# A change to a kernel

A Trainium2 kernel in raw Bass. Each change is traced through the code before it is run; then its result is given, and at the end why.

## The inputs

From the reference program:

~~~python
D_MODEL = 2048
BATCH = 1
SEQ = 512
DEPTH = 2
DEC_BATCH = 1
DEC_SEQ = 64
PAST_LEN = 256
CHUNK = 64
D_MIX = D_MODEL
HEAD_DIM = 128
D_LRU = D_MIX // 2
LRU_BLOCKS = 8
LRU_BLOCK = D_LRU // LRU_BLOCKS
CONV_W = 4
LRU_C = 8.0
D_BAND = D_MIX // 4
N_BAND_HEADS = D_BAND // HEAD_DIM
BAND_PAST_CHUNKS = 8
BAND_PAST = BAND_PAST_CHUNKS * CHUNK
REL_CLIP = 256
D_DSA = D_MIX - D_LRU - D_BAND
N_DSA_HEADS = D_DSA // HEAD_DIM
N_IDX_HEADS = 16
IDX_DIM = 64
TOPK_MAX = 256
Q_BLOCK = 128
ROPE_THETA = 500000.0
ROPE_FRAC = 4
EPS = 1e-6
NEG = -1e30
SPLITS = (D_LRU, D_LRU, D_BAND, D_BAND, D_BAND, D_BAND, D_DSA, D_DSA, D_DSA, D_DSA,
          N_IDX_HEADS * IDX_DIM, IDX_DIM, N_IDX_HEADS)
D_IN = sum(SPLITS)
kernel_name = 'hybrid_streaming_encoder_step'
_drawn_inputs = setup_inputs
def setup_inputs(seed: int = 0) -> dict:
    key = jax.random.key(seed)
    ks = jax.random.split(key, 32)
    f32 = jnp.float32
    def nrm(k, shape, s):
        return jax.random.normal(k, shape, f32) * s
    band_rows = min(BAND_PAST, PAST_LEN)
    return {
        'x_prompt': nrm(ks[0], (BATCH, SEQ, D_MODEL), 1.0),
        'x_sample': nrm(ks[1], (DEC_BATCH, DEC_SEQ, D_MODEL), 1.0),
        'c_prompt': nrm(ks[2], (BATCH, D_MODEL), 1.0),
        'c_sample': nrm(ks[3], (DEC_BATCH, D_MODEL), 1.0),
        'state_conv': nrm(ks[4], (DEPTH, DEC_BATCH, CONV_W - 1, D_LRU), 1.0),
        'state_lru': nrm(ks[5], (DEPTH, DEC_BATCH, D_LRU), 0.5),
        'cache_band_k': nrm(ks[6], (DEPTH, DEC_BATCH, band_rows, N_BAND_HEADS, HEAD_DIM), 1.0),
        'cache_band_v': nrm(ks[7], (DEPTH, DEC_BATCH, band_rows, N_BAND_HEADS, HEAD_DIM), 1.0),
        'cache_dsa_k': nrm(ks[8], (DEPTH, DEC_BATCH, PAST_LEN, N_DSA_HEADS, HEAD_DIM), 1.0),
        'cache_dsa_v': nrm(ks[9], (DEPTH, DEC_BATCH, PAST_LEN, N_DSA_HEADS, HEAD_DIM), 1.0),
        'cache_dsa_idx_k': nrm(ks[10], (DEPTH, DEC_BATCH, PAST_LEN, IDX_DIM), 1.0),
        'g_norm': 1.0 + nrm(ks[11], (DEPTH, D_MODEL), 0.02),
        'w_ada': nrm(ks[12], (DEPTH, D_MODEL, 3 * D_MODEL), 0.5 * D_MODEL ** -0.5),
        'b_ada': nrm(ks[13], (DEPTH, 3 * D_MODEL), 0.02),
        'w_in': nrm(ks[14], (DEPTH, D_MODEL, D_IN), D_MODEL ** -0.5),
        'conv_w': nrm(ks[15], (DEPTH, CONV_W, D_LRU), CONV_W ** -0.5),
        'conv_b': nrm(ks[16], (DEPTH, D_LRU), 0.02),
        'w_rg': nrm(ks[17], (DEPTH, LRU_BLOCKS, LRU_BLOCK, LRU_BLOCK), LRU_BLOCK ** -0.5),
        'b_rg': nrm(ks[18], (DEPTH, D_LRU), 0.02),
        'w_ig': nrm(ks[19], (DEPTH, LRU_BLOCKS, LRU_BLOCK, LRU_BLOCK), LRU_BLOCK ** -0.5),
        'b_ig': nrm(ks[20], (DEPTH, D_LRU), 0.02),
        'lru_lambda': jax.random.uniform(ks[21], (DEPTH, D_LRU), f32, 4.3, 9.0),
        'rel_bias': nrm(ks[22], (DEPTH, N_BAND_HEADS, 2 * REL_CLIP + 1), 0.5),
        'g_branch': 1.0 + nrm(ks[23], (DEPTH, D_MIX), 0.02),
        'w_out': nrm(ks[24], (DEPTH, D_MIX, D_MODEL), D_MIX ** -0.5),
        'g_final': 1.0 + nrm(ks[25], (D_MODEL,), 0.02),
    }
def setup_inputs(seed=0):
    import zlib
    import numpy as np
    out = dict(_drawn_inputs(seed))
    spreads = {}
    factors = {'b_rg': 8.0, 'b_ig': 7.882, 'g_branch': 6.601, 'g_final': 2.725}
    for name, (base, spread) in spreads.items():
        noise = np.random.default_rng([zlib.crc32(name.encode()), seed]).standard_normal(out[name].shape)
        drawn = base * np.exp(spread * noise) if base else spread * noise
        out[name] = __import__('jax').numpy.asarray(drawn.astype(out[name].dtype))
    for name, factor in factors.items():
        out[name] = (out[name] * factor).astype(out[name].dtype)
    return out
~~~

## The kernel

This version passes the check below. Parts that the changes do not touch are left out, as marked.

~~~python
from contextlib import ExitStack
import concourse.bass as bass
import numpy as np
from concourse import mybir
F32 = mybir.dt.float32
F32R = mybir.dt.float32r
BF16 = mybir.dt.bfloat16
ALU = mybir.AluOpType
ACT = mybir.ActivationFunctionType
AX = mybir.AxisListType
P = 128
D_MODEL, SEQ, DEC, PAST, DEPTH = 2048, 512, 64, 256, 2
KT = D_MODEL // P
T = SEQ + DEC
HALF = T // 2
D_LRU, HEADS, HD = 1024, 4, 128
G = D_LRU // P
IDX_HEADS, IDX_DIM, TOPK, TOPK_S = 16, 64, 128, 80
CHUNK, CONV_W, EPS, NEG, TAKEN = 64, 4, 1e-6, -1e30, -3e38
REL = 256
D_IN = 7248
SCALE = float(HD) ** -0.5
IDX_SCALE = float(IDX_DIM) ** -0.5 * float(IDX_HEADS) ** -0.5
ROPE_THETA = 500000.0
KI = 0
QI = 1
LRU = QI + 8
HEAD = LRU + 2 * G
OUT = HEAD + 8 * 4
TILES = OUT + KT
RING = 4
KC = 4
CHUNKS = TILES * 4
USES = ((TILES + 1) // 2, TILES // 2)
COL_KI = 7168
COLS = {"qi": 6144, "xa": 0, "za": 1024}
ADA = 3 * KT
NEW_K = SEQ + PAST
KEYS = NEW_K + DEC
NS = PAST + DEC
W = SEQ + 3 + DEC + 1
S0 = SEQ + 3
WH = W // 2
ACC = {1: 0, 2: 256, 3: 640, 4: 1152}
SEL = {0: 0, 1: 128, 2: 384, 3: 768, 4: 1280}
NK = {0: 128, 1: 256, 2: 384, 3: 512, 4: NS}
NQ = {0: P, 1: P, 2: P, 3: P, 4: DEC}
V1 = {"b_ada": 0, "g_norm": 48, "conv_w": 64, "conv_b": 96, "b_rg": 104, "b_ig": 112, "lam": 120}
V2 = {"g_branch": 0, "state_lru": 16, "state_conv": 24}
V0 = {"c_prompt": 0, "c_sample": 16, "g_final": 32}
def head_col(h, part):
    return 2048 + (h // HEADS) * 2048 + part * 512 + (h % HEADS) * P
def build(nc, inp, out, scratch):
    with ExitStack() as ctx:
        def sb(name, shape, dt=F32):
            return ctx.enter_context(nc.sbuf_tensor(name, shape, dt))
        started = []
        start = {}
        def sem(name, at=0):
            start[name] = at
            s = ctx.enter_context(nc.semaphore(name))
            if at:
                started.append((s, at))
            return s
        xy = sb("xy", [P, KT, T])
        act_hi = sb("act_hi", [P, KT, T], F32R)
        act_lo = sb("act_lo", [P, KT, T], F32R)
        raw = sb("raw", [P, RING, KC, P])
        w_hi = sb("w_hi", [P, RING, KC, P], F32R)
        w_lo = sb("w_lo", [P, RING, KC, P], F32R)
        work = sb("work", [P, 8192])
        lbf = sb("lb", [P, 3 * 584])
        rope = sb("rope", [P, 2, T])
        ki_t = sb("ki_t", [P, KEYS])
# ... lines 75 to 82 left out
        sq = sb("sq", [P, T])
        sqb = sb("sqb", [P, 3, T])
        sqx = sqb[:, 0, :]
        ident = sb("ident", [P, P])
        ones = sb("ones", [P, P])
        swap_i = sb("swap_i", [P, P])
# ... lines 89 to 91 left out
        vec0 = sb("vec0", [P, 48])
        sc = sb("sc", [P, KT, 2])
        mod = sb("mod", [P, ADA, 2])
        hg = sb("hg", [P, KT])
        hb = sb("hb", [P, 2, G])
        sp_ = sb("sp", [P, 6, G])
# ... lines 98 to 103 left out
        def cut(n):
            nonlocal at
            at += n
            return work[:, at - n:at]
        q_t = [cut(T) for _ in range(2)]
        k_t = [cut(KEYS) for _ in range(2)]
        s_sb = [cut(512) for _ in range(2)]
        v_t = cut(T)
        qi_rot = v_t
        ck = cut(2 * P).rearrange("p (b n) -> p b n", b=2)
        cv = cut(2 * P).rearrange("p (b n) -> p b n", b=2)
        bias = cut(512)
        first = at
        p_t = [cut(512) for _ in range(2)]
        v_tok = cut(5 * P).rearrange("p (b n) -> p b n", b=5)
        k_tok = cut(5 * P).rearrange("p (b n) -> p b n", b=5)
        lb = [work[:, first + n * 584:first + (n + 1) * 584] for n in range(2)] \
            + [lbf[:, n * 584:(n + 1) * 584] for n in range(3)] \
            + [work[:, first + 2 * 584:first + 3 * 584]]
        vrow = lb[4][:, 0:2 * P].rearrange("p (a n) -> p a n", a=2)
        d_rot = lb[3]
        ada_w = work[:, :].rearrange("p (s k n) -> p s k n", s=4, k=KT)
        x_row = work[:, :].rearrange("p (s n) -> p s n", s=4)
        x_old = [work[:, n * T:(n + 1) * T] for n in range(4)]
        y_row = [work[:, 2048 + 2048 * j:4096 + 2048 * j] for j in range(2)]
        h_f = [lb[0][:, 0:T], lb[1][:, 0:T]]
        r_x = lb[2][:, 0:T]
        r_b = [lb[2 + j][:, 0:T] for j in range(3)]
        z_t = qi_raw
        proj = [ctx.enter_context(nc.psum_tensor(f"proj{b}", [P, 2, 512], F32)) for b in range(2)]
        misc = ctx.enter_context(nc.psum_tensor("misc", [P, 4, 512], F32))
        s_ps = [misc[:, 0, :], misc[:, 1, :]]
        t_ps = misc[:, 2, :]
        o_ps = misc[:, 3, :]
        const_in = sem("const_in")
        x_in = [sem(f"x_in{s}") for s in range(4)]
        xt_made = sem("xt_made")
        xt_read = sem("xt_read")
        x_kept = sem("x_kept")
        x_whole = sem("x_whole")
        c_row_made = sem("c_row_made")
        c_ready = sem("c_ready")
        vec_in = sem("vec_in")
        vec_made = sem("vec_made")
        vec_ready = sem("vec_ready")
        ada_in = [sem(f"ada_in{s}") for s in range(4)]
        ada_used = sem("ada_used")
        mod_ready = sem("mod_ready")
        ss_made = sem("ss_made")
        ms_ready = sem("ms_ready")
        r_ready = sem("r_ready")
        norm_x = sem("norm_x")
        pad_ready = sem("pad_ready")
        h_split = sem("h_split")
        h_ready = sem("h_ready")
        raw_in = [sem(f"raw_in{s}") for s in range(RING)]
        hi_ready = sem("hi_ready")
        lo_ready = sem("lo_ready", RING)
        chunks_used = sem("chunks_used", RING)
        bank_free = [sem(f"bank_free{b}", 1) for b in range(2)]
        evac = sem("evac")
        swapped = sem("swapped")
        roped = sem("roped")
        rope_in = sem("rope_in")
        ci_in = sem("ci_in")
        ki_ready = sem("ki_ready")
        s_made = sem("s_made")
        s_read = sem("s_read", 1)
        idx_made = sem("idx_made", 1)
# ... lines 173 to 213 left out
        def hold(eng, s, value):
            eng.wait_ge(s, value + start[s.name])
            eng.sem_inc(ticks, 1)
        def chunk_no(l, t, c):
            return l * CHUNKS + t * 4 + c
        def tile_made(eng, l, t):
            hold(eng, chunks_used, chunk_no(l, t, 4))
        block = ctx.enter_context(nc.Block())
        def wide(ps, n=HALF):
            return ps[:, :, 0:n]
        def halves(ap):
            return ap.rearrange("p (a n) -> p a n", a=2)
        def q_cols(b):
            return slice(b * P, b * P + NQ[b])
        def key_cols(b):
            return slice(0, NK[b]) if b < 4 else slice(SEQ, KEYS)
        PARTS = ((0, SEQ, 0), (SEQ, T, 1))
        T_EV = 3 + 8 * 8
        SQ_U = 32
        TOK = 32 * 16
        CONSTS = 8
        @block.sync
        def _(sp):
            for s, n in started:
                sp.sem_inc(s, n)
            for dst, src in (
                (ident[:, :], inp["ident"]), (swap_i[:, :], inp["swap_i"]), (swap_d[:, :], inp["swap_d"]),
                (ones[:, :], inp["ones"]),
                (vrow[0:16, 0, :], inp["c_prompt"].rearrange("a (r p) -> (a r) p", p=P)),
                (vrow[16:32, 0, :], inp["c_sample"].rearrange("a (r p) -> (a r) p", p=P)),
                (vrow[32:48, 0, :], inp["g_final"].rearrange("(r p) -> r p", p=P)),
                (lbf[0:8, 0:384], inp["rel_bias"].rearrange("l h n -> (l h) n")[:, 129:513]),
            ):
                sp.dma_start(dst, src).then_inc(const_in, 16)
# ... lines 248 to 252 left out
            sp.wait_ge(rel_rows, 1)
            sp.dma_start(scratch["rows"], lbf[0:8, 0:640]).then_inc(rel_out, 16)
            sp.wait_ge(rel_out, 16)
            sp.dma_start(scratch["windows"], bass.AP(scratch["rows"].tensor, 0, [[640, 8], [1, P], [1, 512]]))\
                .then_inc(rel_out, 16)
            sp.wait_ge(rel_out, 32)
            sp.dma_start(scratch["windows"][:, 0:CHUNK, 0:CHUNK], inp["blocked"]).then_inc(rel_out, 16)
            sp.wait_ge(x_whole, 1)
            sp.dma_start(scratch["x_keep"][0], xy[:, :, :]).then_inc(x_kept, 16)
            sp.wait_ge(rel_out, 48)
            with sp.Fori(0, DEPTH) as l:
                hold(sp, vec_made, l + 1)
                hold(sp, x_whole, l + 1)
                for n, (name, row, rows) in enumerate((
                    ("b_ada", V1["b_ada"], ADA), ("g_norm", V1["g_norm"], KT),
                    ("conv_w", V1["conv_w"], 4 * G), ("conv_b", V1["conv_b"], G),
                    ("b_rg", V1["b_rg"], G), ("b_ig", V1["b_ig"], G), ("lru_lambda", V1["lam"], G),
                    ("g_branch", V2["g_branch"], KT), ("state_lru", V2["state_lru"], G),
                    ("state_conv", V2["state_conv"], 3 * G),
                )):
                    src = inp[name][l]
                    src = {1: lambda a: a.rearrange("(r p) -> r p", p=P),
                           2: lambda a: a.rearrange("a (r p) -> (a r) p", p=P),
                           3: lambda a: a.rearrange("a b (r p) -> (a b r) p", p=P)}[len(src.shape)](src)
                    sp.dma_start(vrow[row:row + rows, int(n > 6), :], src).then_inc(vec_in, 16)
                hold(sp, tok_out, l * TOK)
                w_ada = inp["w_ada"][l].rearrange("(k p) n -> p k n", p=P)
                for s in range(4):
                    sp.dma_start(ada_w[:, s], w_ada[:, :, s * P:(s + 1) * P]).then_inc(ada_in[s], 16)
                with sp.Fori(1, ADA // 4) as j:
                    for s in range(4):
                        hold(sp, ada_used, l * ADA + j * 4 + (s - 3))
                        sp.dma_start(ada_w[:, s], w_ada[:, :, bass.ds(j * 512 + s * P, P)])\
                            .then_inc(ada_in[s], 16)
                sp.dma_start(rope[:, :, :], inp["rope_i"]).then_inc(rope_in, 16)
                sp.dma_start(ci[:, :, :], inp["cache_dsa_idx_k"][l, 0].rearrange("(b p) n -> p b n", p=P))\
                    .then_inc(ci_in, 16)
                w_in = inp["w_in"][l].rearrange("(k p) n -> p k n", p=P)
                w_out = inp["w_out"][l].rearrange("(k p) n -> p k n", p=P)
                def load(w, t, col, width=P):
                    for c in range(4):
                        hold(sp, lo_ready, chunk_no(l, t, c) + 1 - RING)
                        sp.dma_start(raw[:, c, :, 0:width],
                                     w[:, c * KC:(c + 1) * KC, bass.ds(col, width)]).then_inc(raw_in[c], 16)
                load(w_in, KI, COL_KI, 80)
                with sp.Fori(0, 8) as q:
                    load(w_in, QI + q, COLS["qi"] + q * P)
                with sp.Fori(0, G) as g:
                    load(w_in, LRU + 2 * g, COLS["xa"] + g * P)
                    hold(sp, gates_made, l * G + g)
                    sp.dma_start(w_rg[:, :], inp["w_rg"][l, g]).then_inc(gate_w_in, 16)
                    sp.dma_start(w_ig[:, :], inp["w_ig"][l, g]).then_inc(gate_w_in, 16)
                    load(w_in, LRU + 1 + 2 * g, COLS["za"] + g * P)
                def load_head_extras(h, values):
                    kind = "band" if h < HEADS else "dsa"
                    if values:
                        hold(sp, o_made, (l * 8 + h) * 5)
                    else:
                        hold(sp, y_neg, (l * 8 + h) * 5)
                        if h < HEADS:
                            sp.dma_start(bias, scratch["windows"][l * HEADS + h]).then_inc(bias_in, 16)
                    src = inp[f"cache_{kind}_{'v' if values else 'k'}"][l, 0, :, h % HEADS, :]
                    sp.dma_start(cv if values else ck, src.rearrange("(b p) n -> p b n", p=P))\
                        .then_inc(cv_in if values else ck_in, 16)
                for h in range(8):
# ... lines 318 to 324 left out
                    if h > 0:
                        load_head_extras(h - 1, True)
                    load(w_in, HEAD + 4 * h + 3, head_col(h, 3))
                load_head_extras(7, False)
                load(w_out, OUT, 0)
                load_head_extras(7, True)
                hold(sp, o_made, (l + 1) * 40)
                for s in range(4):
                    sp.dma_start(x_old[s], scratch["x_keep"][l, :, s]).then_inc(old_in[s], 16)
                for j in range(1, 4):
                    load(w_out, OUT + j, j * P)
                with sp.Fori(1, 4) as jj:
                    for s in range(4):
                        hold(sp, x_new, l * KT + 4 * jj + (s - 3))
# ... lines 339 to 352 left out
        def _(pool):
            def split(l, t, width=P):
                for c in range(4):
                    pool.wait_ge(hi_ready, chunk_no(l, t, c) + 1)
                    pool.tensor_tensor(w_lo[:, c, :, 0:width], raw[:, c, :, 0:width],
                                       w_hi[:, c, :, 0:width].bitcast(F32), ALU.subtract)\
                        .then_inc(lo_ready, 1)
            with pool.Fori(0, DEPTH) as l:
                split(l, KI, 80)
                with pool.Fori(1, TILES) as t:
                    split(l, t)
        @block.tensor
        def _(pe):
            pe.wait_ge(const_in, CONSTS * 16)
            pe.transpose(proj[0][:, 0, 0:48], vrow[0:48, 0, :], ident[0:48, 0:48]).then_inc(vec_made, 1)
            for b in range(5):
                n = P if b < 4 else DEC
                pe.wait_ge(x_in[b % 4], 16 * (b // 4 + 1))
                for k4 in range(4):
                    e = 4 * b + k4
                    if e >= 4:
                        pe.wait_ge(xt_read, e - 3)
                    for k in range(4):
                        m = pe.transpose(misc[:, e % 4, k * P:k * P + n],
                                         x_row[0:n, b % 4, (4 * k4 + k) * P:(4 * k4 + k + 1) * P],
                                         ident[0:n, 0:n])
                    m.then_inc(xt_made, 1)
            def sum_squares(ps, src):
                for half in range(2):
                    m = pe.matmul(ps[:, half, 0:HALF], ones[:, :], src[:, half * HALF:(half + 1) * HALF],
                                  start=True, stop=True)
                m.then_inc(ss_made, 1)
            with pe.Fori(0, DEPTH) as l:
                hold(pe, vec_in, (l + 1) * 160)
                hold(pe, x_whole, l + 1)
                pe.transpose(t_ps[:, 0:P], vrow[:, 0, :], ident[:, :])
                pe.transpose(o_ps[:, 0:48], vrow[0:48, 1, :], ident[0:48, 0:48]).then_inc(vec_made, 1)
                hold(pe, bank_free[0], l * USES[0])
                sum_squares(proj[0], sqx)
                pe.wait_ge(c_ready, 1)
                with pe.Fori(0, ADA // 4) as j:
                    for s in range(4):
                        hold(pe, ada_in[s], (l * (ADA // 4) + j + 1) * 16)
                        for k in range(KT):
                            m = pe.matmul(s_ps[0][:, bass.ds(j * 8 + 2 * s, 2)], ada_w[:, s, k, :],
                                          sc[:, k, :], start=(k == 0), stop=(k == KT - 1))
                        m.then_inc(ada_used, 1)
                def chunks(t, b, use, cs, width=P, acts=None):
                    for c in cs:
                        if c == 0:
                            pe.wait_ge(bank_free[b], l * USES[b] + use + 1)
                        if acts is not None:
                            pe.wait_ge(h_ready, l * 2 * KT + acts + (c + 1) * KC)
                        pe.wait_ge(lo_ready, chunk_no(l, t, c) + 1 + RING)
                        for kk in range(KC):
                            k = c * KC + kk
                            for half in range(2):
                                cols = slice(half * HALF, (half + 1) * HALF)
                                dst = proj[b][0:width, half, 0:HALF]
                                pe.matmul(dst, w_hi[:, c, kk, 0:width], act_hi[:, k, cols],
                                          start=(k == 0), stop=False)
                                pe.matmul(dst, w_hi[:, c, kk, 0:width], act_lo[:, k, cols],
                                          start=False, stop=False)
                            for half in range(2):
                                cols = slice(half * HALF, (half + 1) * HALF)
                                m = pe.matmul(proj[b][0:width, half, 0:HALF], w_lo[:, c, kk, 0:width],
                                              act_hi[:, k, cols], start=False, stop=(k == KT - 1))
                        m.then_inc(chunks_used, 1)
                def swap(t_evac, b, perm, src, n, keys=None):
                    hold(pe, evac, l * OUT + t_evac + 1)
                    for half in range(2):
                        if src is not None:
                            m = pe.matmul(proj[b][0:n, half, 0:HALF], perm,
                                          src[0:n, half * HALF:(half + 1) * HALF], start=True, stop=True)
                        else:
                            a, z = ((0, HALF), (HALF, SEQ))[half]
                            m = pe.matmul(proj[b][0:n, half, 0:z - a], perm, keys[0:n, a:z],
                                          start=True, stop=True)
                    if src is None:
                        m = pe.matmul(proj[b][0:n, 1, SEQ - HALF:HALF], perm, keys[0:n, NEW_K:KEYS],
                                      start=True, stop=True, skip_group_check=True)
                    m.then_inc(swapped, 1)
                def t_event(e):
                    hold(pe, t_read, l * T_EV + e)
                def scores(q, first=False):
                    hold(pe, roped, l * 17 + q + 2)
                    for e, (b, hh) in enumerate((b, hh) for b in (1, 2, 3, 4) for hh in range(2)):
                        hold(pe, idx_read, l * 64 + (8 * q + e - 1 if not first or e > 1 else 0))
                        rows = slice(64 * hh, 64 * hh + 64)
                        pe.matmul(s_ps[e % 2][0:NQ[b], 0:NK[b]], qi_rot[rows, q_cols(b)],
                                  ki_t[rows, key_cols(b)], start=True, stop=True).then_inc(idx_made, 1)
                chunks(KI, 0, 0, range(4), 80, acts=0)
                chunks(QI, 1, 0, (0, 1))
# ... lines 446 to 448 left out
                for b in range(2):
                    m = pe.transpose(t_ps[0:64, b * P:(b + 1) * P], ci[:, b, :], ident[:, :])
                m.then_inc(t_made, 1)
                chunks(QI, 1, 0, (2, 3))
                hold(pe, roped, l * 17 + 1)
                t_event(1)
                for b in range(5):
                    m = pe.transpose(t_ps[0:NQ[b], b * 80:b * 80 + 80], qi_raw[0:80, q_cols(b)],
                                     ident[0:80, 0:80])
                m.then_inc(t_made, 1)
                def query_tile(q, b, use, first=False):
                    chunks(QI + q, b, use, (0, 1))
                    swap(QI - 1 + q, 1 - b, swap_i[:, :], qi_raw, P)
                    chunks(QI + q, b, use, (2, 3))
                    if first:
                        hold(pe, ki_ready, l + 1)
                    scores(q - 1, first)
                query_tile(1, 0, 1, True)
                with pe.Fori(0, 3) as it:
                    query_tile(2 * it + 2, 1, it + 1)
                    query_tile(2 * it + 3, 0, it + 2)
                def recurrent_block(g, first=False):
# ... lines 471 to 482 left out
                    for n, w in enumerate((w_rg, w_ig)):
                        for half in range(2):
                            m = pe.matmul(misc[:, 2 * n + half, 0:WH], w[:, :],
                                          lb[1][:, half * WH:(half + 1) * WH], start=True, stop=True)
                    m.then_inc(gates_made, 1)
                recurrent_block(0, True)
                with pe.Fori(1, G) as g:
                    recurrent_block(g)
                def head_side(h, s):
                    q, k, e0 = q_t[h % 2], k_t[h % 2], 3 + 8 * h
                    def score(b):
                        if b < 2:
                            hold(pe, s_read, l * 40 + 5 * h)
                        else:
                            hold(pe, s_read, l * 40 + 5 * h + b - 1)
                        pe.matmul(s_ps[b % 2][0:NQ[b], 0:NK[b]], q[:, q_cols(b)], k[:, key_cols(b)],
                                  start=True, stop=True).then_inc(s_made, 1)
                    def turn(b, e):
                        t_event(e0 + e)
                        hold(pe, p_ready, l * 40 + 5 * h + b + 1)
                        for j in range(0, NK[b], P):
                            n = min(P, NK[b] - j)
                            m = pe.transpose(t_ps[0:n, j:j + NQ[b]], s_sb[b % 2][0:NQ[b], j:j + n],
                                             ident[0:NQ[b], 0:NQ[b]])
                        m.then_inc(t_made, 1)
# ... lines 508 to 564 left out
                for h in range(9):
                    for s in range(8):
# ... lines 567 to 577 left out
                        elif s == 6:
                            hold(pe, stat_ready, l + 1)
                            pe.transpose(t_ps[0:64, 0:P], stat[:, :, :].rearrange("p a g -> p (a g)"),
                                         ident[:, :]).then_inc(t_made, 1)
                        if HEADS <= h < 8 and s in (2, 4):
                            part = s // 2 - 1
# ... lines 584 to 589 left out
                def out_tile(j, b, use, first=False):
                    chunks(OUT + j, b, use, range(4), acts=KT if first else None)
# ... lines 592 to 611 left out
        def _(act):
            act.wait_ge(c_row_made, 1)
            act.activation(sq[:, 0:32], vec0[:, 0:32], ACT.Tanh, scale=0.5).then_inc(c_row_made, 1)
            def square(u, src, ready, value):
                hold(act, ready, value)
                hold(act, sq_used, u)
                act.activation(sq[:, :], src, ACT.Square).then_inc(sq_made, 1)
# ... lines 619 to 621 left out
            with act.Fori(0, DEPTH) as l:
# ... lines 623 to 627 left out
                def root(r, n):
                    hold(act, ms_ready, l * 4 + n + 1)
                    act.activation(r, r, ACT.Sqrt).then_inc(r_ready, 1)
                def upper(t, cs, width=P):
                    for c in cs:
                        hold(act, raw_in[c], (l * TILES + t + 1) * 16)
                        hold(act, chunks_used, chunk_no(l, t, c) + 1 - RING)
                        act.activation(w_hi[:, c, :, 0:width], raw[:, c, :, 0:width], ACT.Copy)\
                            .then_inc(hi_ready, 1)
# ... lines 637 to 649 left out
                def take(t, b, pairs, free):
                    for dst, src in pairs:
                        act.activation(dst, src, ACT.Copy)
                    act.drain().then_inc(evac, 1)
                    if free:
                        act.drain().then_inc(bank_free[b], 1)
                def t_take(e, pairs):
                    hold(act, t_made, l * T_EV + e + 1)
                    for dst, src in pairs:
                        act.activation(dst, src, ACT.Copy)
                    act.drain().then_inc(t_read, 1)
# ... lines 661 to 678 left out
                def take_query(q, b):
                    tile_made(act, l, QI + q)
                    hold(act, roped, l * 17 + q + 1)
                    take(QI + q, b, [(halves(qi_raw[:, :]), wide(proj[b]))], False)
                take_query(0, 1)
                def relus(q, first=False):
                    for e, (b, hh) in enumerate((b, hh) for b in (1, 2, 3, 4) for hh in range(2)):
                        hold(act, idx_made, l * 64 + 8 * q + e + 1)
                        hold(act, relu_used, l * 64 + (8 * q + e - 1 if not first or e > 1 else 0))
                        act.activation(s_sb[e % 2][0:NQ[b], 0:NK[b]], s_ps[e % 2][0:NQ[b], 0:NK[b]],
                                       ACT.Relu, scale=IDX_SCALE).then_inc(idx_read, 1)
                def query_tile(q, b, first=False):
                    upper(QI + 1 + q, range(4))
                    take_query(q, b)
                    relus(q - 1, first)
# ... lines 694 to 697 left out
                def take_input(g):
                    tile_made(act, l, LRU + 2 * g)
                    hold(act, conv_ready, l * G + g)
                    hold(act, pad_ready, l + 1)
                    take(LRU, 1, [(lb[0][:, 3:3 + HALF], proj[1][:, 0, 0:HALF]),
                                  (lb[0][:, 3 + HALF:3 + SEQ], proj[1][:, 1, 0:SEQ - HALF]),
                                  (lb[0][:, S0 + 3:S0 + 3 + DEC], proj[1][:, 1, SEQ - HALF:HALF])], True)
                def take_gate_path(t, b, n):
                    tile_made(act, l, t)
                    hold(act, zs_ready, l * 16 + n)
                    act.activation(halves(z_t[:, :]), wide(proj[b]), ACT.Tanh, scale=0.5)
                    act.drain().then_inc(evac, 1)
# ... lines 710 to 724 left out
                def square_states(g):
                    hold(act, hs_ready, l * G + g + 1)
                    hold(act, sq_used, KT + l * SQ_U + g)
                    act.activation(sq[:, 0:SEQ], lb[4][:, 0:SEQ], ACT.Square)
                    act.activation(sq[:, SEQ:T], lb[4][:, S0:S0 + DEC], ACT.Square)
                    act.drain().then_inc(sq_made, 1)
# ... lines 731 to 749 left out
                    def exp(b):
                        hold(act, y_neg, l * 40 + 5 * h + b + 1)
                        x = s_sb[b % 2][0:NQ[b], 0:NK[b]]
                        act.activation(x, x, ACT.Exp, scale=-1.0, bias=nmx[0:NQ[b], b % 2:b % 2 + 1],
                                       accum_out=rsum[0:NQ[b], b % 2:b % 2 + 1])
                        act.drain().then_inc(exp_made, 1)
                    def take_turned(b, e):
                        hold(act, o_made, l * 40 + 5 * h + max(b - 1, 0))
                        if b < 4:
                            t_take(e0 + e, [(p_t[b % 2][:, 0:NK[b]], t_ps[:, 0:NK[b]])])
                        else:
                            t_take(e0 + e, [
                                (p_t[0][:, 0:2 * P].rearrange("p (b n) -> p b n", b=2)[:, :, 0:DEC],
                                 t_ps[:, 0:2 * P].rearrange("p (b n) -> p b n", b=2)[:, :, 0:DEC]),
                                (p_t[0][0:DEC, 2 * P:2 * P + DEC], t_ps[0:DEC, 2 * P:2 * P + DEC])])
                    def give(name, dst, tile):
                        act.dma_start(dst, tile).then_inc(tok_out, 16)
# ... lines 767 to 852 left out
                def out_tile(j, last=False):
                    if not last:
                        upper(OUT + 1 + j, range(4))
                    square(KT + l * SQ_U + KT + j, xy[:, j, :] if isinstance(j, int)
                           else xy[:, bass.ds(j, 1), :].rearrange("p a n -> p (a n)"),
                           x_new, l * KT + j + 1)
                    act.dma_start(scratch["x_keep"][l + 1, :, j], xy[:, j, :] if isinstance(j, int)
                                  else xy[:, bass.ds(j, 1), :].rearrange("p a n -> p (a n)"))\
                        .then_inc(x_kept, 16)
                with act.Fori(0, KT - 1) as j:
                    out_tile(j)
                out_tile(KT - 1, True)
            act.wait_ge(ms_ready, DEPTH * 4 + 1)
            act.activation(r_x, r_x, ACT.Sqrt).then_inc(r_ready, 1)
# ... lines 867 to 876 left out
        def _(dve):
            def tt(o, a, b, op):
                return dve.tensor_tensor(o, a, b, op)
            def stt(o, a, s, b, op0, op1):
                return dve.scalar_tensor_tensor(out=o, in0=a, scalar=s, in1=b, op0=op0, op1=op1)
# ... lines 882 to 886 left out
            for n in range(2):
                dve.tensor_scalar(lbf[0:8, 384 + n * P:384 + (n + 1) * P], ones[0:8, :], lbf[0:8, 383:384],
                                  None, ALU.mult)
            dve.drain().then_inc(rel_rows, 1)
# ... lines 891 to 893 left out
            for a in range(2):
                c = slice(KT * a, KT * a + KT)
                stt(sc[:, :, a], sq[:, c], 1.0, vec0[:, c], ALU.add, ALU.mult)
            dve.drain()
            dve.tensor_scalar(sc[:, :, :], sc[:, :, :], 0.5, None, ALU.mult).then_inc(c_ready, 1)
            for b in range(5):
                n = P if b < 4 else DEC
# ... lines 901 to 906 left out
            def add_squares(dst, u):
                hold(dve, sq_made, u + 1)
                tt(dst, dst, sq[:, :], ALU.add)
                dve.drain().then_inc(sq_used, 1)
# ... lines 911 to 913 left out
            def mean_square(ps, dst, n, value):
                hold(dve, ss_made, value)
                dve.tensor_scalar(halves(dst), wide(ps), 1.0 / n, EPS, ALU.mult, ALU.add)
                dve.drain()
                dve.reciprocal(dst, dst)
                dve.drain().then_inc(ms_ready, 1)
            with dve.Fori(0, DEPTH) as l:
                hold(dve, vec_made, l + 2)
                dve.tensor_copy(vec1[:, :], t_ps[:, 0:P])
                dve.tensor_copy(vec2[:, :], o_ps[:, 0:48])
                dve.drain().then_inc(vec_ready, 1)
                dve.tensor_scalar(hg[:, :], vec2[:, 0:KT], 0.5, None, ALU.mult)
                dve.tensor_scalar(hb[:, :, :], vec1[:, V1["b_rg"]:V1["lam"]]
# ... lines 927 to 931 left out
                dve.tensor_scalar(m_, vec1[:, V1["lam"]:], -1.0, 0.0, ALU.mult, ALU.max)
                dve.drain()
                dve.reciprocal(z_, z_)
                dve.drain()
                tt(z_, z_, e_, ALU.mult)
                dve.drain()
                tt(z2, z_, z_, ALU.mult)
                dve.drain()
                dve.tensor_scalar(p_, z2, 1.0 / 17, 1.0 / 15, ALU.mult, ALU.add)
                dve.drain()
                for n in (13, 11, 9, 7, 5, 3, 1):
                    tt(p_, p_, z2, ALU.mult)
                    dve.drain()
                    dve.tensor_scalar(p_, p_, 1.0 / n, None, ALU.add)
                    dve.drain()
                stt(p_, z_, 2.0, p_, ALU.mult, ALU.mult)
                dve.drain()
                tt(p_, p_, m_, ALU.add)
                dve.drain()
                dve.tensor_scalar(sp_[:, 4, :], p_, 2.0, None, ALU.mult)
                dve.tensor_scalar(sp_[:, 5, :], p_, -4.0, None, ALU.mult)
                hold(dve, ada_used, (l + 1) * ADA)
                made = s_ps[0][:, 0:2 * ADA].rearrange("p (j a) -> p j a", a=2)
                for a in range(2):
                    tt(mod[:, :, a], made[:, :, a], vec1[:, 0:ADA], ALU.add)
                dve.drain()
                for a in range(2):
                    stt(mod[:, KT:2 * KT, a], mod[:, KT:2 * KT, a], 1.0,
                        vec1[:, V1["g_norm"]:V1["g_norm"] + KT], ALU.add, ALU.mult)
                dve.drain().then_inc(mod_ready, 1)
                def lower(k, src, base):
                    hold(dve, h_split, l * 2 * KT + base + k + 1)
                    tt(act_lo[:, k, :], src, act_hi[:, k, :].bitcast(F32), ALU.subtract)\
                        .then_inc(h_ready, 1)
                hold(dve, x_kept, 16 + l * KT * 16)
                hold(dve, r_ready, l * 4 + 1)
                for k in range(KT + 1):
                    if k < KT:
                        tt(xy[:, k, :], xy[:, k, :], r_x, ALU.mult).then_inc(norm_x, 1)
                    if k > 0:
                        lower(k - 1, h_f[(k - 1) % 2], 0)
                dve.drain()
                dve.memset(lb[0][:, 0:3], 0.0)
                dve.memset(lb[0][:, S0 + 3 + DEC:W + 4], 0.0)
                dve.memset(lb[0][:, S0:S0 + 3], 0.0)
                dve.drain().then_inc(pad_ready, 1)
                dve.memset(sqb[:, :, :], 0.0)
                dve.memset(acc[:, :], 0.0)
                def rotate(n, raw_parts, rot, b, table):
                    hold(dve, swapped, l * 17 + n + 1)
                    rows = rot.shape[0]
                    tt(halves(rot), wide(proj[b])[0:rows], halves(rope[0:rows, 1, :]), ALU.mult)
                    dve.drain().then_inc(bank_free[b], 1)
                    for x, a, z in raw_parts:
                        tt(x, x, rope[0:rows, 0, a:z], ALU.mult)
                    dve.drain()
# ... lines 988 to 991 left out
                def query(q, b, first=False):
                    if not first:
                        hold(dve, idx_made, l * 64 + 8 * q)
                    rotate(q + 1, [(qi_raw[:, :], 0, T)], qi_rot[:, :], b, 0)
                    tt(qi_rot[:, :], qi_rot[:, :], qi_raw[:, :], ALU.add)
                    dve.drain().then_inc(roped, 1)
                def add_scores(q):
                    for e, (b, hh) in enumerate((b, hh) for b in (1, 2, 3, 4) for hh in range(2)):
                        hold(dve, idx_read, l * 64 + 8 * q + e + 1)
                        a = acc[0:NQ[b], ACC[b]:ACC[b] + NK[b]]
                        stt(a, s_sb[e % 2][0:NQ[b], 0:NK[b]],
                            kw_tok[0:NQ[b], b, bass.ds(IDX_DIM + 2 * q + hh, 1)], a, ALU.mult, ALU.add)\
                            .then_inc(relu_used, 1)
                        if hh == 0:
                            dve.drain()
                hold(dve, t_read, l * T_EV + 2)
                query(0, 1, True)
                add_scores(0)
                with dve.Fori(0, 3) as it:
                    query(2 * it + 1, 0)
                    add_scores(2 * it + 1)
# ... lines 1013 to 1021 left out
                def best(blocks, rows):
                    for n, b in enumerate(blocks):
                        dve.max(top8[0:rows, n, :], acc[0:rows, ACC[b]:ACC[b] + NK[b]])
                    dve.drain()
                    for n, b in enumerate(blocks):
                        a = acc[0:rows, ACC[b]:ACC[b] + NK[b]]
                        dve.match_replace(a, top8[0:rows, n, :], a, TAKEN)
                    dve.drain()
                def col(v, base, g):
                    return v[:, bass.ds(base + g, 1)]
                def convolve(g):
                    state = vec2[:, V2["state_conv"]:V2["state_conv"] + 3 * G]\
                        .rearrange("p (j g) -> p j g", g=G)
                    dve.tensor_copy(lb[0][:, S0:S0 + 3], state[:, :, bass.ds(g, 1)]
                                    .rearrange("p j a -> p (j a)"))
                    hold(dve, evac, l * OUT + LRU + 2 * g + 1)
                    dve.drain()
                    x, y = lb[0], lb[1][:, 0:W]
                    dve.tensor_copy(stat[:, 0:3, bass.ds(g, 1)].rearrange("p j a -> p (j a)"),
                                    x[:, SEQ:SEQ + 3])
                    dve.tensor_copy(stat[:, 4:7, bass.ds(g, 1)].rearrange("p j a -> p (j a)"),
                                    x[:, S0 + DEC:S0 + DEC + 3])
                    dve.tensor_scalar(y, x[:, 0:W], col(vec1, V1["conv_w"], g), col(vec1, V1["conv_b"], g),
                                      ALU.mult, ALU.add)
                    for j in range(1, CONV_W):
# ... lines 1047 to 1049 left out
                def gate_path(t, b, dst):
                    hold(dve, evac, l * OUT + t + 1)
                    stt(halves(dst), halves(z_t[:, :]), 1.0, wide(proj[b]), ALU.add, ALU.mult)
                    dve.drain().then_inc(bank_free[b], 1)
                    dve.drain().then_inc(zs_ready, 1)
                def tile(v, j):
                    return v[:, bass.ds(j, 1), :].rearrange("p a n -> p (a n)")
# ... lines 1057 to 1077 left out
                def recurrent_block(g, first=False):
                    if not first:
                        recur(g - 1)
                    convolve(g)
                    for _ in range(2):
                        best((1, 2, 3), P)
                    gate_path(LRU + 1 + 2 * g, 0, tile(xy, g))
# ... lines 1085 to 1103 left out
                    def normalise(b):
                        hold(dve, exp_made, l * 40 + 5 * h + b + 1)
                        r = rinv[0:NQ[b], b % 2:b % 2 + 1]
                        dve.reciprocal(r, rsum[0:NQ[b], b % 2:b % 2 + 1])
                        dve.drain()
                        x = s_sb[b % 2][0:NQ[b], 0:NK[b]]
                        dve.tensor_scalar(x, x, r, None, ALU.mult)
                        dve.drain().then_inc(p_ready, 1)
# ... lines 1112 to 1175 left out
                def out_tile(j, jj, s):
                    b = (OUT + s) % 2
                    tile_made(dve, l, OUT + j)
                    hold(dve, old_in[s], (l * 4 + jj + 1) * 16)
                    x = tile(xy, j)
                    for half, a, z, w in ((0, 0, HALF, 0), (1, HALF, SEQ, 0), (1, SEQ, T, 1)):
                        gate = mod[:, bass.ds(2 * KT + j, 1), w:w + 1].rearrange("p a n -> p (a n)")
                        stt(x[:, a:z], proj[b][:, half, a - half * HALF:z - half * HALF], gate,
                            x_old[s][:, a:z], ALU.mult, ALU.add)
                    dve.drain().then_inc(bank_free[b], 1)
                    dve.drain().then_inc(x_new, 1)
                    add_squares(sqx, KT + l * SQ_U + KT + j)
# ... lines 1188 to 1197 left out
_INS = ["x_prompt", "x_sample", "c_prompt", "c_sample", "state_conv", "state_lru", "cache_band_k",
# ... lines 1199 to 1201 left out
_OUTS = {
# ... lines 1203 to 1212 left out
def _rotary(rows, group, width):
    pos = np.concatenate([np.arange(SEQ), PAST + np.arange(DEC)]).astype(np.float32)
    half = width // 2
    inv = np.float32(ROPE_THETA) ** (-np.arange(half, dtype=np.float32) / np.float32(half))
    ang = pos[None] * inv[:, None].astype(np.float32)
    table = np.zeros((rows, 2, T), np.float32)
    table[:, 0] = 1
    for r in range(0, rows, group):
        table[r:r + half, 0] = table[r + half:r + width, 0] = np.cos(ang)
        table[r:r + half, 1] = -np.sin(ang)
        table[r + half:r + width, 1] = np.sin(ang)
    return table
def _swaps(rows, group, width):
    m = np.zeros((rows, rows), np.float32)
    for r in range(0, rows, group):
        for n in range(width):
            m[r + n, r + (n + width // 2) % width] = 1
    return m
def _constants():
    return {
        "ident": np.eye(P, dtype=np.float32), "ones": np.ones((P, P), np.float32),
        "swap_i": _swaps(P, 64, 16), "swap_d": _swaps(32, 32, 32),
        "blocked": np.full((8, CHUNK, CHUNK), NEG, np.float32),
        "rope_i": _rotary(P, 64, 16), "rope_d": _rotary(32, 32, 32),
    }
def kernel(**inputs):
# ... lines 1239 to 1246 left out
    for name, a in arrays.items():
        ins[name[3:]] = nc.dram_tensor(name, a.shape, mybir.dt.from_np(a.dtype), kind="ExternalInput").ap()
    for name, shape in _OUTS.items():
        outs[name] = nc.dram_tensor(f"out_{name}", shape, F32, kind="ExternalOutput").ap()
    scratch = {
        "rows": nc.dram_tensor("rel_rows", (8, 640), F32, kind="Internal").ap(),
        "windows": nc.dram_tensor("rel_windows", (8, P, 512), F32, kind="Internal").ap(),
        "x_keep": nc.dram_tensor("x_keep", (DEPTH + 1, P, KT, T), F32, kind="Internal").ap(),
# ... lines 1255 to 1259 left out
~~~

## The check

Each version is built for the chip and then run in the instruction-level simulator with its race detector on. The run must end, and the outputs must be finite and agree with the reference within bounds. A version can fail by a data race, a semaphore race, a deadlock, NaN or inf, wrong values, a read of memory that it has not written, or a refusal by the build. The simulator fills memory that was never written with NaN and refuses most reads of bytes that still belong to an earlier tile.

## Change 1, to the kernel above

~~~diff
--- before.py
+++ after.py
@@ -35,6 +35,8 @@
 COL_KI = 7168
 COLS = {"qi": 6144, "xa": 0, "za": 1024}
 ADA = 3 * KT
+AB = 512
+ADA_BLOCKS = ADA * P // AB
 NEW_K = SEQ + PAST
 KEYS = NEW_K + DEC
 NS = PAST + DEC
@@ -122,7 +124,8 @@
             + [work[:, first + 2 * 584:first + 3 * 584]]
         vrow = lb[4][:, 0:2 * P].rearrange("p (a n) -> p a n", a=2)
         d_rot = lb[3]
-        ada_w = work[:, :].rearrange("p (s k n) -> p s k n", s=4, k=KT)
+        ada_w = work[:, :].rearrange("p (s k n) -> p s k n", s=4, k=KC)
+        ada_row = [sqb[0:2, n, 0:AB] for n in (1, 2)]
         x_row = work[:, :].rearrange("p (s n) -> p s n", s=4)
         x_old = [work[:, n * T:(n + 1) * T] for n in range(4)]
         y_row = [work[:, 2048 + 2048 * j:4096 + 2048 * j] for j in range(2)]
@@ -148,6 +151,8 @@
         vec_ready = sem("vec_ready")
         ada_in = [sem(f"ada_in{s}") for s in range(4)]
         ada_used = sem("ada_used")
+        ada_read = sem("ada_read", 2)
+        ada_turned = sem("ada_turned", 2)
         mod_ready = sem("mod_ready")
         ss_made = sem("ss_made")
         ms_ready = sem("ms_ready")
@@ -277,13 +282,15 @@
                     sp.dma_start(vrow[row:row + rows, int(n > 6), :], src).then_inc(vec_in, 16)
                 hold(sp, tok_out, l * TOK)
                 w_ada = inp["w_ada"][l].rearrange("(k p) n -> p k n", p=P)
+                def load_ada(s, col):
+                    sp.dma_start(ada_w[:, s], w_ada[:, s * KC:(s + 1) * KC, bass.ds(col, AB)])\
+                        .then_inc(ada_in[s], 16)
                 for s in range(4):
-                    sp.dma_start(ada_w[:, s], w_ada[:, :, s * P:(s + 1) * P]).then_inc(ada_in[s], 16)
-                with sp.Fori(1, ADA // 4) as j:
+                    load_ada(s, 0)
+                with sp.Fori(1, ADA_BLOCKS) as j:
                     for s in range(4):
-                        hold(sp, ada_used, l * ADA + j * 4 + (s - 3))
-                        sp.dma_start(ada_w[:, s], w_ada[:, :, bass.ds(j * 512 + s * P, P)])\
-                            .then_inc(ada_in[s], 16)
+                        hold(sp, ada_used, (l * ADA_BLOCKS + j) * 4 + (s - 3))
+                        load_ada(s, j * AB)
                 sp.dma_start(rope[:, :, :], inp["rope_i"]).then_inc(rope_in, 16)
                 sp.dma_start(ci[:, :, :], inp["cache_dsa_idx_k"][l, 0].rearrange("(b p) n -> p b n", p=P))\
                     .then_inc(ci_in, 16)
@@ -390,13 +397,31 @@
                 hold(pe, bank_free[0], l * USES[0])
                 sum_squares(proj[0], sqx)
                 pe.wait_ge(c_ready, 1)
-                with pe.Fori(0, ADA // 4) as j:
+                def modulate(j, n):
+                    hold(pe, ada_read, l * ADA_BLOCKS + j - 1)
                     for s in range(4):
-                        hold(pe, ada_in[s], (l * (ADA // 4) + j + 1) * 16)
-                        for k in range(KT):
-                            m = pe.matmul(s_ps[0][:, bass.ds(j * 8 + 2 * s, 2)], ada_w[:, s, k, :],
-                                          sc[:, k, :], start=(k == 0), stop=(k == KT - 1))
+                        hold(pe, ada_in[s], (l * ADA_BLOCKS + j + 1) * 16)
+                        for kk in range(KC):
+                            k = s * KC + kk
+                            m = pe.matmul(s_ps[n][0:2, :], sc[:, k, :], ada_w[:, s, kk, :],
+                                          start=(k == 0), stop=(k == KT - 1))
                         m.then_inc(ada_used, 1)
+                def turn_modulation(j, n):
+                    hold(pe, ada_read, l * ADA_BLOCKS + j + 1)
+                    for i in range(AB // P):
+                        m = pe.matmul(t_ps[:, bass.ds(j * 8 + 2 * i, 2)], ada_row[n][:, i * P:(i + 1) * P],
+                                      ident[0:2, 0:2], start=True, stop=True)
+                    m.then_inc(ada_turned, 1)
+                modulate(0, 0)
+                hold(pe, vec_ready, l + 1)
+                with pe.Fori(0, ADA_BLOCKS // 2 - 1) as i:
+                    modulate(2 * i + 1, 1)
+                    turn_modulation(2 * i, 0)
+                    modulate(2 * i + 2, 0)
+                    turn_modulation(2 * i + 1, 1)
+                modulate(ADA_BLOCKS - 1, 1)
+                turn_modulation(ADA_BLOCKS - 2, 0)
+                turn_modulation(ADA_BLOCKS - 1, 1)
                 def chunks(t, b, use, cs, width=P, acts=None):
                     for c in cs:
                         if c == 0:
@@ -950,8 +975,13 @@
                 dve.drain()
                 dve.tensor_scalar(sp_[:, 4, :], p_, 2.0, None, ALU.mult)
                 dve.tensor_scalar(sp_[:, 5, :], p_, -4.0, None, ALU.mult)
-                hold(dve, ada_used, (l + 1) * ADA)
-                made = s_ps[0][:, 0:2 * ADA].rearrange("p (j a) -> p j a", a=2)
+                with dve.Fori(0, ADA_BLOCKS // 2) as i:
+                    for n in range(2):
+                        hold(dve, ada_used, (l * ADA_BLOCKS + 2 * i + n + 1) * 4)
+                        hold(dve, ada_turned, l * ADA_BLOCKS + 2 * i + n - 1)
+                        dve.tensor_copy(ada_row[n], s_ps[n][0:2, :]).then_inc(ada_read, 1)
+                hold(dve, ada_turned, (l + 1) * ADA_BLOCKS)
+                made = t_ps[:, 0:2 * ADA].rearrange("p (j a) -> p j a", a=2)
                 for a in range(2):
                     tt(mod[:, :, a], made[:, :, a], vec1[:, 0:ADA], ALU.add)
                 dve.drain()
~~~

### Trace

1. The diff, hunk by hunk.
   - Constants: `AB` = 512 and `ADA_BLOCKS` = 48*128/512 = 12.
   - Views: `ada_w` becomes [P, 4, 4, 512] over `work`. `ada_row` is two [2, 512] views of `sqb` planes 1 and 2.
   - Semaphores: `ada_read` and `ada_turned`, both starting at 2.
   - Sync: `load_ada`, one slot per group of four k, 12 blocks.
   - PE: `modulate` writes `s_ps[n][0:2, :]` (misc banks 0 and 1). `turn_modulation` writes `t_ps` (misc bank 2), after a new hold on `vec_ready`.
   - DVE: 12 copies from `s_ps[n]` to `ada_row[n]`; `made` now reads `t_ps[:, 0:96]`.

2. Shapes of the load. 4*4*512 = 8192 is exactly `work`, and slot s still covers bytes of columns 2048s to 2048s+2047. The source `w_ada[:, s*KC:(s+1)*KC, ds(col, 512)]` is [128, 4, 512], as is the slot. The last block starts at column 11*512 = 5632 and ends at 6144 = 3*2048, inside the matrix.

3. Slot reuse. Can a load overwrite weights still being multiplied? Block j, slot s waits for 4(12l+j)+s-3. With l=0, j=1, s=0 that is 1, the first `ada_used` increment. With j=11, s=3 it is 44, the end of block 10. In layer 1, j=1, s=0 it is 49, one past layer 0's 48. Each wait names the matmul group that last read that slot. Each `ada_in[s]` has one transfer in flight, and PE waits for (12l+j+1)*16. The Trainium skill's DMA page says only the full 16 shows that all data landed, and the wait uses whole multiples.

4. The swapped matmul. The stationary operand is `sc[:, k, :]` [128, 2], the moving one is `ada_w[:, s, kk, :]` [128, 512], and the output is [2, 512] fp32, exactly 2 KiB or one bank. k = 4s+kk runs 0 to 15, with `start` only at 0 and `stop` only at 15. Could a start flag clear these bits mid-group? Turns target bank 2 and come between whole `modulate` calls, so bank n sees no other start inside a group.

5. The turn. `ada_row[n][:, i*P:(i+1)*P]` is [2, 128] stationary and `ident[0:2, 0:2]` is moving; both start at partition 0. The output [128, 2] holds element (m, a) = row a, column 128i+m of the block. It goes to columns 8j+2i, or tile 4j+i, which is what `"p (j a) -> p j a"` expects. For j=11, i=3 the columns are 94 and 95. Every one of the 96 columns is written. Each `start=True` here clears bits, not data, per the skill's PSUM page, and no later matmul accumulates onto the earlier columns, so their values stay.

6. Semaphores, with the starting 2 subtracted. PE order is M0, M1, T0, M2, T1, M3, T2, and so on. M(j) needs reads >= j-1, T(j) needs reads >= j+1, and copy C(j) needs `ada_used` >= 4(j+1) and turns >= j-1.
   - C0: after M0, turns >= -1. C1: after M1, turns >= 0.
   - T0 needs C0. M2 needs one read, C0, which emptied bank 0. C2 needs M2 and T0; T0 precedes M2.
   - Middle, i=2: M5, T4, M6, T5. M6 needs reads 5 (C0 to C4). C6 needs turns 5 (T0 to T4), and T4 precedes M6.
   - Last trip, i=4: M9, T8, M10, T9; then M11, T10, T11. The counts reach 12 reads and 12 turns, and `made` waits for 12(l+1).
   - Layer 1 begins M0 at reads >= 11 of 12. The first copy needs turns >= 11 of 12. Both are already met.

   No cycle appears.

7. Can the initial increments cause an ambiguous wait? M0 waits for an actual value of 1, and DVE cannot increment `ada_read` before M0 has run, so Sync's 2 is seen first. C0 waits for an actual `ada_turned` of 1, and T0 needs C0. The same argument applies.

8. Bank collisions. DVE reads bank 0 in C0 while PE writes bank 1 in M1 and bank 2 later. M2 returns to bank 0 only after C0's completion increment. At the end DVE reads bank 2 only after T11. Nothing printed has ACT reading misc during this stretch.

9. `t_ps` first held the transposed vectors. Could T0 overwrite columns 0:8 before DVE copies `vec1`? T0 needs C0, which stands after the `vec1` copy and its drain in DVE order, so this closes even apart from `hold(pe, vec_ready, l + 1)`. An additional increment of `vec_ready` in an unseen line would therefore not open it.

10. After the stage, PE reuses `t_ps` for `ci` following `chunks(KI, ...)`, which waits for `h_ready`. DVE increments that in `lower`, after the adds that read `made` and their drain. Reuse of `s_ps` is ordered by the same chain.

11. `ada_row` lifetime. C(j) overwrites T(j-2)'s operand only after its `ada_turned`. That turn waited on the earlier copy's completion, which also orders the two DVE writes to one row. `dve.memset(sqb[:, :, :], 0.0)` comes after the wait for all 12 turns. `sqx` is plane 0, so the sum of squares is not touched. Do the last layer's branch sums still need planes 1 and 2? `mean_square` waits for `ss_made` on DVE before continuing, and layer 1's copies follow in DVE order. Some of its call sites are left out.

12. Does PE's new dependence on DVE close a loop through ACT or Sync? Before these copies DVE runs the softplus steps; ACT's matching lines 623 to 627 are left out, but stand before `upper` is defined. Sync reaches the raw loads only after block 11, and PE already needed DVE's `mod` to continue. The printed lines show no wait of DVE, ahead of C0, on anything after the ada loads. `h_f` in `work` is written after `mod_ready`, hence after all weight reads.

13. Operand legality: DVE copies one PSUM input to SBUF in fp32, and PE reads SBUF and writes PSUM. No SBUF is added. The two new semaphores raise the count slightly. The `ticks` semaphore gains more increments, and any other uses of it would be in left-out lines.

14. Weighing: no printed line yields a fault. The riskiest new access is the reuse of `t_ps` for the turned rows, closed by T0's wait on `ada_read`, which follows the `vec1` copy. Next is the two-buffer handshake, closed by the counts j-1, j+1 and j-1. The forecast is that the version passes; the remaining doubt lies in the unseen ACT lines and `ticks`.

Verdict before the run: it passes the check (chance of passing: 88 in 100).

### Result

The version passed the check.

## Why change 1 passed

A near version failed with a data race:

~~~text
RaceCondition: Single-core race (core 0)
WRITE(lb) without proper synchronization with prior op WRITE(lb) which is Activation instruction #20, but this WRITE is only synchronized with Activation instructions through #19.
Prior Instruction I-9445 : ACT Activation out=[dt.float32@lb_set:[[1752, 128], [1, 576]]] in=[dt.float32@lb_set:[[1752, 128], [1, 576]], 0, 1, 0] func=ActivationFunctionType.Sqrt  update:S[r_ready]++1
Current Instruction I-13180 : DVE TensorCopy out=[dt.float32@lb_set:[[1752, 2], [1, 512]]] in=[dt.float32@misc_set:[[2048, 2], [1, 512]]]  update:S[ada_read]++1
~~~

From that version to this one:

~~~diff
--- before.py
+++ after.py
@@ -126,5 +126,5 @@
         d_rot = lb[3]
         ada_w = work[:, :].rearrange("p (s k n) -> p s k n", s=4, k=KC)
-        ada_row = [lbf[0:2, n * AB:(n + 1) * AB] for n in range(2)]
+        ada_row = [sqb[0:2, n, 0:AB] for n in (1, 2)]
         x_row = work[:, :].rearrange("p (s n) -> p s n", s=4)
         x_old = [work[:, n * T:(n + 1) * T] for n in range(4)]
@@ -410,6 +410,6 @@
                     hold(pe, ada_read, l * ADA_BLOCKS + j + 1)
                     for i in range(AB // P):
-                        m = pe.transpose(t_ps[:, bass.ds(j * 8 + 2 * i, 2)], ada_row[n][:, i * P:(i + 1) * P],
-                                         ident[0:2, 0:2])
+                        m = pe.matmul(t_ps[:, bass.ds(j * 8 + 2 * i, 2)], ada_row[n][:, i * P:(i + 1) * P],
+                                      ident[0:2, 0:2], start=True, stop=True)
                     m.then_inc(ada_turned, 1)
                 modulate(0, 0)
~~~

The easiest place to break was the home of the two staging rows. DVE writes them while ACT may still be finishing the norm factor, because `hold(dve, r_ready, l * 4 + 1)` stands only after `mod_ready`.

This version uses `ada_row = [sqb[0:2, n, 0:AB] for n in (1, 2)]`. Those planes are separate from `r_x` and from `sqx`, which is plane 0, and `dve.memset(sqb[:, :, :], 0.0)` comes after the wait for all 12 turns.

The near version had `lbf[0:2, n * AB:(n + 1) * AB]`. `r_x` is `lb[2][:, 0:T]`, which is `lbf[:, 0:576]`. Row 0 covered columns 0:512 of it and row 1 columns 512:576. The message names exactly this pair: ACT's Sqrt I-9445, updating `r_ready`, and DVE's TensorCopy I-13180, updating `ada_read`. DVE was synchronized with Activation instructions only through #19, and the Sqrt is #20. The rule is the checker's, from the message: two writes to the same bytes need an order. Waiting earlier would not have saved that placement, since the copies would then destroy factors that `tt(xy[:, k, :], xy[:, k, :], r_x, ALU.mult)` still reads (not run).

The handshake holds as well: copy j needs j-1 turns, and turn j needs j+1 copies. The near diff also replaces `pe.transpose` by `pe.matmul`; the message says nothing about that.

On a chip. No chip run of this version is shown, and a pass in the simulator leaves that open.

The trace in hindsight. The forecast was right. Steps 1 and 11 come nearest to the real risk: step 1 places the rows in planes 1 and 2, and step 11 keeps `sqx` apart and puts the memset after the turns. Step 6 decided the handshake; its counts recompute, including C6 needing 5 turns and the end at 12 reads and 12 turns. The closing step ranks the `t_ps` reuse as riskiest, while the near run shows that row placement against `r_x` was the sharper one; no step compares the rows with `r_x`. Step 11's layer 1 argument and step 12's ACT argument rested partly on left-out lines, and step 13 left any other uses of `ticks` open. The pass settles these doubts for the checker only.

To carry over. When a change stages data in a borrowed buffer, list every alias of those bytes and check that each pending writer and reader is ordered with the new write, and that no later reader still needs the old bytes, as with `lbf` and `r_x` here.
